# A change to a kernel

A Trainium2 kernel in raw Bass. Each change is traced through the code before it is run; then its result is given, and at the end why.

## The inputs

From the reference program:

~~~python
D_MODEL = 1024
BATCH = 1
SEQ = 512
DEPTH = 2
DEC_BATCH = 8
DEC_SEQ = 1
PAST_LEN = 4096
PAGE_SIZE = 128
N_AB = (DEPTH + 1) // 2
N_C = DEPTH // 2
EPS = 1e-6
D_A = D_MODEL // 2
CONV_W = 31
H_B = 4
D_BV = D_MODEL // 2
D_BK = D_BV // 2
DK_B = D_BK // H_B
DV_B = D_BV // H_B
GATE_RANK = 16
GATE_TAU = 16.0
GLA_CHUNK = 64
D_IN_AB = 2 * D_A + 2 * D_BK + 2 * D_BV + GATE_RANK
H_C = 16
D_NOPE = 64
D_ROPE = 32
D_V = 64
R_Q = 384
R_KV = 256
D_IN_C = R_Q + R_KV + D_ROPE
ROPE_BASE = 10000.0
MLA_SCALE = (D_NOPE + D_ROPE) ** -0.5
Q_BLOCK = 128
H_P = 8
N_KEYS = 128
N_EXPERTS = N_KEYS * N_KEYS
D_KEY = 256
D_HALF = D_KEY // 2
TOPK = 16
PEER_BLOCK = 128
kernel_name = 'hybrid_conv_gla_mla_peer_step'
~~~

The reference program's inputs, by name, type and shape:

~~~text
x_prompt: float32 [1, 512, 1024]
x_sample: float32 [8, 1, 1024]
cache_ckv: float32 [1, 320, 128, 256]
cache_kpe: float32 [1, 320, 128, 32]
state_conv: float32 [1, 8, 30, 512]
state_gla: float32 [1, 8, 4, 64, 128]
page_table: int32 [8, 32]
ab_norm: float32 [1, 1024]
ab_w_in: float32 [1, 1024, 2576]
conv_w: float32 [1, 31, 512]
conv_b: float32 [1, 512]
conv_ln_g: float32 [1, 512]
conv_ln_b: float32 [1, 512]
gla_w_gate: float32 [1, 16, 256]
gla_b_gate: float32 [1, 256]
gla_head_g: float32 [1, 128]
ab_w_out: float32 [1, 1024, 1024]
c_norm: float32 [1, 1024]
c_w_in: float32 [1, 1024, 672]
c_q_norm: float32 [1, 384]
c_kv_norm: float32 [1, 256]
c_w_q_b: float32 [1, 384, 1536]
c_w_uk: float32 [1, 256, 16, 64]
c_w_uv: float32 [1, 256, 16, 64]
c_w_out: float32 [1, 1024, 1024]
ffn_norm: float32 [2, 1024]
peer_w_q: float32 [2, 1024, 2048]
peer_keys: float32 [2, 8, 2, 128, 128]
peer_u: float32 [2, 16384, 1024]
peer_v: float32 [2, 16384, 1024]
final_norm: float32 [1024]
~~~

## The kernel

This version passes the check below. Parts that the changes do not touch are left out, as marked.

~~~python
from contextlib import ExitStack
import numpy as np
import concourse.bass as bass
from concourse import mybir
F32 = mybir.dt.float32
I32 = mybir.dt.int32
U32 = mybir.dt.uint32
ALU = mybir.AluOpType
ACT = mybir.ActivationFunctionType
AX = mybir.AxisListType
D_MODEL, SEQ, DEC_BATCH, PAST_LEN, PAGE = 1024, 512, 8, 4096, 128
EPS = 1e-6
D_A, CONV_W, H_B, D_BV, D_BK, DK_B, DV_B, GATE_RANK = 512, 31, 4, 512, 256, 64, 128, 16
GATE_TAU = 16.0
D_IN_AB = 2 * D_A + 2 * D_BK + 2 * D_BV + GATE_RANK
H_C, D_NOPE, D_ROPE, D_V, R_Q, R_KV = 16, 64, 32, 64, 384, 256
# ... lines 17 to 19 left out
H_P, N_KEYS, D_KEY, D_HALF, TOPK = 8, 128, 256, 128, 16
# ... lines 21 to 23 left out
NT = SEQ // 128
# ... lines 25 to 34 left out
def signals(nc, ctx, prefix):
    made = []
    def done():
# ... lines 38 to 45 left out
K_AT, Q_AT, V_AT = 2 * D_A + D_BK, 2 * D_A, 2 * D_A + 2 * D_BK
PADDED = SEQ + 32
def even_layer(nc, w, out, ident, x_sb):
    with ExitStack() as ctx:
        def sb(name, shape, dt=F32):
            return ctx.enter_context(nc.sbuf_tensor("a_" + name, shape, dt))
# ... lines 52 to 63 left out
        def kDT(c, g):
            at = Q_AT + 256 * (c % 2) + 128 * g
            return w_in[:, c // 2, at:at + 128]
        def state(c, g, rows=slice(0, 128)):
            at = Q_AT + 256 * ((c - 1) % 2) + 128 * g
            return w_in[rows, 4 + (c - 1) // 2, at:at + DV_B]
        s_smp = w_in[:, 4:6, V_AT:V_AT + D_MODEL].rearrange("p g (b v) -> p g b v", b=DEC_BATCH)
# ... lines 71 to 87 left out
        rstd = sb("rstd", [128, NT + 1])
# ... lines 89 to 126 left out
        def by_head(t, c, h):
            at = 512 * (h % 2) + 256 * (c % 2) + 128 * (h // 2)
# ... lines 129 to 142 left out
        ms_act, ms_dve, root_ready, xs_ready, xT_ps, xT_ready = (sem(n) for n in ("ms_act", "ms_dve", "root_ready", "xs_ready", "xT_ps", "xT_ready"))
# ... lines 144 to 152 left out
        conv_ready, conv_smp, mean_ps, xc_ready, sq_ready, var_ps, lnroot_ready, ln_ready, conv_out = (sem(n) for n in (
# ... lines 154 to 188 left out
        def _(pool):
# ... lines 190 to 221 left out
            for g in range(2):
                nc.gpsimd.tensor_tensor(s_smp[:, g], s_smp[:, g], bc(la_smp[:, g, :].unsqueeze(2), [128, DEC_BATCH, DV_B]), ALU.mult).then_inc(s_decayed, 1)
# ... lines 224 to 226 left out
        def _(act):
# ... lines 228 to 232 left out
            for t, spare in ((1, v[:, 0:2, :]), (3, v[:, 2:4, :]), (NT, r[:, 0:2, :])):
                n = rows_of(t)
                act.wait_ge(x_in[t], 16)
                nc.scalar.activation(spare[0:n], x_sb[0:n, t, :].rearrange("p (a b) -> p a b", a=2), ACT.Square, scale=D_MODEL ** -0.5,
                                     accum_out=ms[0:n, t:t + 1]).then_inc(ms_act, 1)
            act.wait_ge(ms_act, 3)
            act.wait_ge(ms_dve, 2)
            nc.scalar.activation(rstd[:], ms[:], ACT.Sqrt, bias=eps[:]).then_inc(root_ready, 1)
# ... lines 241 to 254 left out
            def rows_out(t):
                bank = ps[3 - t % 2]
                act.wait_ge(row_ps, t + 1)
                nc.scalar.copy(v[:, t, :], bank[:, 0:512]).then_inc(row_act, 1)
# ... lines 259 to 266 left out
            def bT_out(t):
                act.wait_ge(bT_ps, t + 1)
                nc.scalar.copy(xT[:, 4:8, cols_of(t)], ps[3][:, 512 * (t % 2):512 * (t % 2) + 512].rearrange("p (c n) -> p c n", c=4)).then_inc(bT_ready, 1)
            act.wait_ge(chan_ps, 1)
            nc.scalar.copy(halves(glow[:]), pair(ps[0])).then_inc(chan_act, 1)
            act.wait_ge(chan_ps, 2)
            nc.scalar.copy(halves(kT[:, 0, 0:TOK]), pair(ps[1])).then_inc(chan_act, 1)
# ... lines 274 to 276 left out
            nc.scalar.activation(absl, absl, ACT.Exp, scale=-1.0).then_inc(act_step, 1)
# ... lines 278 to 280 left out
            nc.scalar.copy(halves(kT[:, 1, 0:TOK]), pair(ps[0])).then_inc(chan_act, 1)
# ... lines 282 to 284 left out
            nc.scalar.mul(halves(qT[:, 0, 0:TOK]), pair(ps[1]), DK_B ** -0.5).then_inc(chan_act, 1)
            level_exp(0)
            act.wait_ge(chan_ps, 5)
            nc.scalar.mul(halves(qT[:, 1, 0:TOK]), pair(ps[2]), DK_B ** -0.5).then_inc(chan_act, 1)
# ... lines 289 to 306 left out
            nc.scalar.copy(qk_cols(0, 2), ps[0][:, :].rearrange("p (a n) -> p a n", a=2)).then_inc(kdt_ready, 1)
            nc.scalar.copy(k_rows[:], ps[1][:, 0:DK_B]).then_inc(krow_ready, 1)
# ... lines 309 to 312 left out
            nc.scalar.copy(v_smp[:], ps[3][:, 0:128]).then_inc(smp_v, 1)
# ... lines 314 to 322 left out
            nc.scalar.copy(u_rows[:], ps[2][0:PAD, 0:512]).then_inc(tail_ready, 1)
            nc.scalar.copy(us_rows[:], ps[2][0:DEC_BATCH, 512:1024]).then_inc(tail_ready, 1)
            bT_out(3)
            act.wait_ge(so_ps, 1)
            nc.scalar.activation(junk[:, 0, :], ps[3][:, 0:128], ACT.Square, scale=DV_B ** -0.5, accum_out=hms[:, NT, 0:1]).then_inc(osq_ready, 1)
# ... lines 328 to 330 left out
            nc.scalar.copy(xT[:, 4:8, SEQ:PADDED], ps[3][:, 512:640].rearrange("p (c n) -> p c n", c=4)).then_inc(bT_ready, 1)
            for b in range(2):
                act.wait_ge(xc_ready, b + 1)
                nc.scalar.activation(xT[:, 0:4, half_of(b)], conv[:, :, half_of(b)], ACT.Square).then_inc(sq_ready, 1)
# ... lines 335 to 337 left out
            for b in range(2):
                act.wait_ge(ln_ready, b + 1)
                for c in range(4):
                    nc.scalar.activation(xT[:, c, half_of(b)], conv[:, c, half_of(b)], ACT.Silu, scale=chan[:, 1, c:c + 1], bias=chan[:, 2, c:c + 1]).then_inc(conv_out, 1)
            act.wait_ge(ys_ps, 1)
            for j in range(4):
                nc.scalar.copy(y_smp[:, 256 * j:256 * j + 256], ps[0][32 * j:32 * j + DEC_BATCH, 0:256]).then_inc(ys_ready, 1)
        @block.vector
        def _(dve):
            steps = [0]
            def step(ins):
# ... lines 349 to 352 left out
            for t in (0, 2):
                dve.wait_ge(x_in[t], 16)
                xv = x_sb[:, t, :].rearrange("p (a b) -> p a b", a=2)
                nc.vector.tensor_tensor_reduce(u[:, 2 * (t // 2):2 * (t // 2) + 2, PAD:PAD + 512], xv, xv, 1.0 / D_MODEL, 0.0, ALU.mult, ALU.add, ms[:, t:t + 1]).then_inc(ms_dve, 1)
            dve.wait_ge(root_ready, 1)
            step(nc.vector.reciprocal(rstd[:], rstd[:]))
            def xT_out(t):
                n = rows_of(t)
                dve.wait_ge(xT_ps, t + 1)
                nc.vector.tensor_tensor(xT[:, :, cols_of(t)], ps[2 + t % 2][:, :].rearrange("p (k n) -> p k n", k=KC)[:, :, 0:n],
                                        bc(norm_col[:].unsqueeze(2), [128, KC, n]), ALU.mult).then_inc(xT_ready, 1)
            dve.wait_ge(norm_in, 48)
            for t in range(NT + 1):
# ... lines 366 to 368 left out
                nc.vector.tensor_scalar(xs[0:n, t % 2, :], x_sb[0:n, t, :], rstd[0:n, t:t + 1], None, ALU.mult).then_inc(xs_ready, 1)
# ... lines 370 to 372 left out
            for g in range(2):
                dve.wait_ge(la_ps, g + 1)
                nc.vector.tensor_scalar(halves(la[:, g, :]), pair(ps[2 + g]), gate_b[:, g:g + 1], None, ALU.add).then_inc(la_in, 1)
# ... lines 376 to 421 left out
            done = {}
            def taps(c0, first, end):
                for i in range(first, end):
                    for c in (c0, c0 + 1):
# ... lines 426 to 428 left out
                        else:
                            dve.wait_ge(conv_ready, done[c])
                            ins = nc.vector.scalar_tensor_tensor(out=conv[:, c, 0:SEQ], in0=u[:, c, i:i + SEQ], scalar=conv_wc[:, c, i:i + 1],
# ... lines 432 to 443 left out
            def next_state(c):
# ... lines 445 to 447 left out
                for g in range(2):
                    for h in range(2):
                        rows = slice(64 * h, 64 * h + 64)
# ... lines 451 to 510 left out
            for g in range(2):
                dve.wait_ge(skv_ps, g + 1)
                dve.wait_ge(s_decayed, g + 1)
                nc.vector.tensor_tensor(s_smp[:, g], s_smp[:, g], ps[2 + g][:, :].rearrange("p (b v) -> p b v", b=DEC_BATCH), ALU.add).then_inc(skv_used, 1)
# ... lines 515 to 517 left out
            nc.vector.tensor_tensor(conv[:, :, SEQ:TOK], conv[:, :, SEQ:TOK], bc(chan[:, 0, :].unsqueeze(2), [128, 4, DEC_BATCH]), ALU.add).then_inc(conv_smp, 1)
# ... lines 519 to 533 left out
            for t in range(NT):
                if t == 3:
                    dve.wait_ge(ys_ready, 4)
                    nc.vector.tensor_tensor(x_sb[0:DEC_BATCH, NT, :], x_sb[0:DEC_BATCH, NT, :], y_smp, ALU.add).then_inc(y_used, 1)
                dve.wait_ge(y_ps, t + 1)
                nc.vector.tensor_tensor(x_sb[:, t, :], x_sb[:, t, :], ps[t][:, :], ALU.add).then_inc(y_used, 1)
        @block.tensor
        def _(pe):
            pe.wait_ge(ident_in, 16)
            for t in range(NT + 1):
                n = rows_of(t)
                pe.wait_ge(xs_ready, t + 1)
                if t >= 2:
                    pe.wait_ge(xT_ready, t - 1)
# ... lines 548 to 550 left out
            pe.wait_ge(xT_ready, NT + 1)
# ... lines 552 to 569 left out
            def gate(c):
# ... lines 571 to 608 left out
            def level(l):
# ... lines 610 to 615 left out
                for cp in range(2):
# ... lines 617 to 619 left out
                    for c in (2 * cp, 2 * cp + 1):
                        for h in range(H_B):
                            rows = slice(64 * (h % 2), 64 * (h % 2) + 64)
# ... lines 623 to 625 left out
            def turn_keys():
# ... lines 627 to 632 left out
                for h in range(H_B):
                    rows = slice(64 * (h % 2), 64 * (h % 2) + 64)
# ... lines 635 to 645 left out
            def outputs(t):
# ... lines 647 to 650 left out
                for h in range(H_B):
                    rows = slice(64 * (h % 2), 64 * (h % 2) + 64)
# ... lines 653 to 656 left out
            def b_transposed(t):
# ... lines 658 to 663 left out
                for c in range(4):
                    at = 512 * (t % 2) + 128 * c
# ... lines 666 to 674 left out
            def sample_outer(g):
# ... lines 676 to 681 left out
                for b in range(2):
                    for h in (2 * g, 2 * g + 1):
                        at, rows = slice(32 * h, 32 * h + DEC_BATCH), slice(64 * (h % 2), 64 * (h % 2) + 64)
# ... lines 685 to 687 left out
            def sample_read():
                pe.wait_ge(skv_used, 2)
                pe.wait_ge(q_own_ready, 2)
                for b in range(DEC_BATCH):
                    for h in range(H_B):
                        rows = slice(64 * (h % 2), 64 * (h % 2) + 64)
# ... lines 694 to 707 left out
            def variance(b):
                pe.wait_ge(sq_ready, b + 1)
# ... lines 710 to 749 left out
            gate(0)
# ... lines 751 to 753 left out
            gate(1)
# ... lines 755 to 768 left out
            gate(2)
            value(2)
            gate(3)
# ... lines 772 to 782 left out
            outputs(3)
            b_transposed(2)
            last_rows()
            b_transposed(3)
            sample_outer(0)
            sample_outer(1)
            out_gla(0)
            sample_read()
            out_gla(1)
            sample_turned()
            mean(0)
            mean(1)
            variance(0)
            variance(1)
            out_gla(2)
            out_conv(0)
            out_conv(1)
            out_gla(3)
# ... lines 801 to 807 stand in the diff
NW = NT * H_P
AHEAD = 2
SMP_AT = NW - H_P
TILE_ENDS = tuple(H_P * t + H_P - AHEAD - 1 for t in range(NT - 1))
SMP_NORM, SMP_FIRST, SMP_SECOND, SMP_ROUTE = 16, 18, 19, 20
def peer_layer(nc, w, layer, ident, x_sb):
    with ExitStack() as ctx:
        def sb(name, shape, dt=F32):
            return ctx.enter_context(nc.sbuf_tensor(f"p{layer}_{name}", shape, dt))
        def psum(name, shape):
            return ctx.enter_context(nc.psum_tensor(f"p{layer}_{name}", shape, F32))
        sem = signals(nc, ctx, f"p{layer}_")
        rows = sb("rows", [128, RING, 2 * D_MODEL])
        w_q = sb("w_q", [128, KC, H_P * D_KEY])
        keysT = sb("keysT", [128, 2 * H_P * N_KEYS])
        gain = sb("gain", [128, D_MODEL])
        eps = sb("eps", [128, 1])
        iota16 = sb("iota16", [128, TOPK])
        spread = sb("spread", [DEC_BATCH, 128])
        own_row = sb("own_row", [128, DEC_BATCH])
        low_half = sb("low_half", [128, 2])
        x_n = sb("x_n", [128, 2, D_MODEL])
# ... lines 830 to 853 stand in the diff
        ex_sum = sb("ex_sum", [128, 1])
# ... lines 855 to 868 stand in the diff
        s_bank = psum("s_bank", [128, 512])
        gain_in, small_in, keys_in, zeroed = sem("gain_in"), sem("small_in"), sem("keys_in"), sem("zeroed")
        w_q_in = [sem("w_q_first"), sem("w_q_second"), sem("w_q_rest")]
        sq_ready, root_ready, inv_ready, xn_ready, xT_ps, xT_ready = (sem(n) for n in ("sq_ready", "root_ready", "inv_ready", "xn_ready", "xT_ps", "xT_ready"))
        smp_sq, smp_root, smp_inv, smp_x, smp_xT_ps, smp_xT, smp_spread, smp_full = (sem(n) for n in (
            "smp_sq", "smp_root", "smp_inv", "smp_x", "smp_xT_ps", "smp_xT", "smp_spread", "smp_full"))
        q_ps, q_ready, qT_ps, qT_ready, s_ps, s_ready, smp_s_ps, smp_s = (sem(n) for n in (
            "q_ps", "q_ready", "qT_ps", "qT_ready", "s_ps", "s_ready", "smp_s_ps", "smp_s"))
        rt, looked, routed, rel_ready, ex_ready, ex_inverse, gates_ready, smp_step = (sem(n) for n in (
            "rt", "looked", "routed", "rel_ready", "ex_ready", "ex_inverse", "gates_ready", "smp_step"))
        rows_in = [sem(f"rows_in{i}") for i in range(RING)]
        dotted, gelud, gated_ready, diag_ready, rows_used, acc_used = (sem(n) for n in ("dotted", "gelud", "gated_ready", "diag_ready", "rows_used", "acc_used"))
        R_STEPS = 18
        block = ctx.enter_context(nc.Block())
        def first_slot(n):
            return TOPK * n + (H_P if n >= SMP_AT else 0)
        SMP_SLOT = TOPK * SMP_AT
        def route_no(m):
            return m + (m >= SMP_ROUTE + AHEAD)
        SMP_ROUTE_NO = SMP_ROUTE + AHEAD
        def query_no(m):
            return m + (m > SMP_FIRST + AHEAD) + (m > SMP_SECOND + AHEAD)
        def smp_query_no(u):
            return (SMP_FIRST, SMP_SECOND)[u] + AHEAD + 1 + u
        @block.sync
        def _(sp):
            sp.dma_start(gain[:], w["ffn_norm"][layer:layer + 1, :].to_broadcast([128, D_MODEL])).then_inc(gain_in, 16)
            for heads, arrived in (((0, 1), w_q_in[0]), ((1, 2), w_q_in[1]), ((2, H_P), w_q_in[2])):
# ... lines 897 to 906 left out
        def _(pool):
            nc.gpsimd.memset(eps[:], EPS).then_inc(zeroed, 1)
            nc.gpsimd.memset(xT_smp[:], 0.0).then_inc(zeroed, 1)
            def gather(slot, at):
                if slot >= RING:
                    pool.wait_ge(rows_used, slot - RING + 1)
                nc.gpsimd.indirect_dma_start(out=rows[:, slot % RING, :], out_offset=None, in_=w[f"peer_uv{layer}"],
                                             in_offset=bass.IndirectOffsetOnAxis(ap=at, axis=0)).then_inc(rows_in[slot % RING], 16)
            for n in range(NW):
                if n == SMP_AT:
                    pool.wait_ge(smp_step, 6)
                    for k in range(H_P):
                        gather(SMP_SLOT + k, smp_ids[:, k:k + 1])
                pool.wait_ge(routed, route_no(n) + 1)
                for k in range(TOPK):
                    gather(first_slot(n) + k, ids[:, n % (AHEAD + 1), k:k + 1])
        @block.scalar
        def _(act):
            def mean_square(t):
# ... lines 926 to 933 stand in the diff
                act.wait_ge(xT_ps, t + 1)
# ... lines 935 to 941 stand in the diff
                act.wait_ge(smp_xT_ps, 1)
                src = turn[:, :].rearrange("p (k n) -> p k n", k=KC)[:, :, 0:DEC_BATCH]
                for u in range(2):
                    for twin in range(2):
                        at = DEC_BATCH * u + 16 * twin
                        nc.scalar.copy(xT_smp[:, u, :, at:at + DEC_BATCH], src).then_inc(smp_xT, 1)
            def smp_spread_out():
                act.wait_ge(smp_spread, 1)
                nc.scalar.copy(x_smp[:], turn[:, :]).then_inc(smp_full, 1)
            def q_out(i):
                act.wait_ge(q_ps, i + 1)
                nc.scalar.copy(q_rows[:], q_bank[:, 0:D_KEY]).then_inc(q_ready, 1)
            def qT_out(i, dst):
                act.wait_ge(qT_ps, i + 1)
                nc.scalar.copy(dst, q_bank[:, 256:512].rearrange("p (c n) -> p c n", c=2)).then_inc(qT_ready, 1)
            def s_out(m):
                act.wait_ge(s_ps, m + 1)
                if m:
                    act.wait_ge(routed, route_no(m - 1) + 1)
# ... lines 961 to 967 stand in the diff
                    act.wait_ge(gates_ready, r)
                nc.scalar.activation(ex[:], rel[:], ACT.Exp, accum_out=ex_sum[:]).then_inc(ex_ready, 1)
            def weigh(slot, gate, unit=ident, n=128):
                i = slot // GROUP
                for j in range(GROUP):
                    k = slot + j
                    act.wait_ge(dotted, k + 1)
                    nc.scalar.activation(acts[:, i % 4, j:j + 1], dots[:, i % 4, j:j + 1], ACT.Gelu).then_inc(gelud, 1)
# ... lines 976 to 984 stand in the diff
            act.wait_ge(zeroed, 2)
            mean_square(0)
            xT_out(0)
            q_out(0)
            qT_out(0, qT[:])
            s_out(0)
            q_out(1)
            qT_out(1, qT[:])
            exps(0)
            s_out(1)
            exps(1)
            for n in range(NW):
                m = n + AHEAD
                i = first_slot(n) // GROUP
                if n == SMP_AT:
                    act.wait_ge(smp_step, 6)
                    for g in range(H_P // GROUP):
                        weigh(SMP_SLOT + GROUP * g, smp_gates[:, GROUP * g:GROUP * g + GROUP], own_row, DEC_BATCH)
                if n in TILE_ENDS:
                    mean_square(n // H_P + 1)
# ... lines 1005 to 1008 left out
                act.wait_ge(gates_ready, route_no(n) + 1)
# ... lines 1010 to 1024 left out
                if n == SMP_FIRST or n == SMP_SECOND:
                    q_out(smp_query_no(n - SMP_FIRST))
                gelu(i + 5)
                if n == SMP_FIRST or n == SMP_SECOND:
                    qT_out(smp_query_no(n - SMP_FIRST), qT_smp[:, n - SMP_FIRST])
                if n in TILE_ENDS:
                    xT_out(n // H_P + 1)
                gelu(i + 6)
                if m < NW:
                    exps(route_no(m))
                gelu(i + 7)
                if n == SMP_SECOND:
                    smp_s_out()
        @block.vector
        def _(dve):
            def normalise(t):
                dve.wait_ge(root_ready, t + 1)
                nc.vector.reciprocal(rstd[:], rstd[:]).then_inc(inv_ready, 1)
# ... lines 1043 to 1045 left out
                nc.vector.scalar_tensor_tensor(out=x_n[:, t % 2, :], in0=x_sb[:, t, :], scalar=rstd[:], in1=gain[:], op0=ALU.mult, op1=ALU.mult).then_inc(xn_ready, 1)
            def smp_normalise():
                dve.wait_ge(smp_root, 1)
                nc.vector.reciprocal(rstd[0:DEC_BATCH, :], rstd[0:DEC_BATCH, :]).then_inc(smp_inv, 1)
                dve.wait_ge(smp_inv, 1)
                nc.vector.scalar_tensor_tensor(out=x_smp[0:DEC_BATCH, :], in0=x_sb[0:DEC_BATCH, NT, :], scalar=rstd[0:DEC_BATCH, :], in1=gain[0:DEC_BATCH, :],
                                               op0=ALU.mult, op1=ALU.mult).then_inc(smp_x, 1)
            def first8(r, src):
                for c in range(2):
                    nc.vector.max(top[:, c, 0:8], src[:, c, :]).then_inc(rt, 1)
                for c in range(2):
                    dve.wait_ge(rt, r * R_STEPS + 1 + c)
                    nc.vector.max_index(topi[:, c, 0:8], top[:, c, 0:8], src[:, c, :]).then_inc(rt, 1)
                for c in range(2):
                    nc.vector.match_replace(s2[:, c, :], top[:, c, 0:8], src[:, c, :], NEG).then_inc(rt, 1)
            def next8(r):
                for c in range(2):
                    dve.wait_ge(rt, r * R_STEPS + 5 + c)
                    nc.vector.max(top[:, c, 8:16], s2[:, c, :]).then_inc(rt, 1)
                for c in range(2):
# ... lines 1066 to 1078 stand in the diff
                nc.vector.max(best[:, 8:16], c2flat).then_inc(rt, 1)
                dve.wait_ge(rt, r * R_STEPS + 16)
                nc.vector.max_index(besti[:, 8:16], best[:, 8:16], c2flat).then_inc(rt, 1)
                nc.vector.tensor_scalar(rel[:], best[:], best[:, 0:1], None, ALU.subtract).then_inc(rel_ready, 1)
            def lookup(r, dst):
                dve.wait_ge(rt, r * R_STEPS + 17)
                nc.vector.tensor_scalar(split[:, 0, :], besti[:], 4, None, ALU.logical_shift_right)
                nc.vector.tensor_scalar(split[:, 1, :], besti[:], 15, None, ALU.bitwise_and).then_inc(rt, 1)
                dve.wait_ge(rt, r * R_STEPS + 18)
                nc.vector.tensor_copy(splitf[:], split[:]).then_inc(looked, 1)
                dve.wait_ge(looked, 4 * r + 1)
                nc.vector.tensor_tensor(hit[:].rearrange("p c k j -> p (c k) j"), bc(splitf[:].rearrange("p c k -> p (c k)").unsqueeze(2), [128, 2 * TOPK, TOPK]),
                                        bc(iota16[:].unsqueeze(1), [128, 2 * TOPK, TOPK]), ALU.is_equal).then_inc(looked, 1)
                dve.wait_ge(looked, 4 * r + 2)
                nc.vector.tensor_tensor(hit[:], hit[:], bc(topf[:].unsqueeze(2), [128, 2, TOPK, TOPK]), ALU.mult).then_inc(looked, 1)
                dve.wait_ge(looked, 4 * r + 3)
                nc.vector.tensor_reduce(sel[:].rearrange("p c k -> p (c k)"), hit[:].rearrange("p c k j -> p (c k) j"), AX.X, ALU.add).then_inc(looked, 1)
                dve.wait_ge(looked, 4 * r + 4)
                nc.vector.scalar_tensor_tensor(out=dst, in0=sel[:, 0, :], scalar=float(N_KEYS), in1=sel[:, 1, :], op0=ALU.mult, op1=ALU.add).then_inc(routed, 1)
            def softmax(r, dst):
                dve.wait_ge(ex_ready, r + 1)
                nc.vector.reciprocal(ex_inv[:], ex_sum[:]).then_inc(ex_inverse, 1)
                dve.wait_ge(ex_inverse, r + 1)
                nc.vector.tensor_scalar(dst, ex[:], ex_inv[:], None, ALU.mult).then_inc(gates_ready, 1)
            def smp_slots():
                dve.wait_ge(routed, SMP_ROUTE_NO + 1)
                dve.wait_ge(gates_ready, SMP_ROUTE_NO + 1)
                for i, dst in ((0, smp_ids), (1, smp_gates)):
                    nc.vector.tensor_scalar(smp_low[:, i, :], smp_pick[:, i, 0:H_P], low_half[:, 0:1], None, ALU.mult).then_inc(smp_step, 1)
                dve.wait_ge(smp_step, 2)
                for i, dst in ((0, smp_ids), (1, smp_gates)):
                    nc.vector.scalar_tensor_tensor(out=dst[:], in0=smp_pick[:, i, H_P:TOPK], scalar=low_half[:, 1:2], in1=smp_low[:, i, :], op0=ALU.mult, op1=ALU.add).then_inc(smp_step, 2)
            def dot(slot, x):
                for j in range(GROUP):
                    k = slot + j
                    dve.wait_ge(rows_in[k % RING], 16 * (k // RING + 1))
                    nc.vector.tensor_tensor_reduce(rows[:, k % RING, 0:D_MODEL], rows[:, k % RING, 0:D_MODEL], x, 1.0, 0.0,
                                                   ALU.mult, ALU.add, dots[:, slot // GROUP % 4, j:j + 1]).then_inc(dotted, 1)
            def add_to_x(done, t):
                n = rows_of(t)
                dve.wait_ge(rows_used, (128, 256, 384, 392, 520)[done])
                nc.vector.tensor_tensor(x_sb[0:n, t, :], x_sb[0:n, t, :], acc[done % 2][0:n, :], ALU.add).then_inc(acc_used, 1)
            def sample_slots():
                for g in range(H_P // GROUP):
                    slot = SMP_SLOT + GROUP * g
                    if g == 0:
                        dve.wait_ge(smp_full, 1)
                        dve.wait_ge(smp_step, 6)
                    dot(slot, x_smp[:])
                    if g == 2:
                        add_to_x(2, 2)
            dve.wait_ge(gain_in, 16)
            normalise(0)
            dve.wait_ge(small_in, 64)
            for m in range(AHEAD):
                dve.wait_ge(s_ready, m + 1)
                first8(m, s)
                next8(m)
                pairs(m)
                lookup(m, ids[:, m, :])
                softmax(m, gates[:, m, :])
            for n in range(NW):
                m, t = n + AHEAD, n // H_P
# ... lines 1142 to 1144 left out
                if n % H_P == 0:
                    dve.wait_ge(xn_ready, t + 1)
                for g in range(GROUPS):
                    slot = first_slot(n) + GROUP * g
                    dot(slot, x)
# ... lines 1150 to 1153 left out
                    if g == 1 and n in (H_P, 2 * H_P):
# ... lines 1155 to 1157 left out
                    if n == SMP_ROUTE:
                        r = SMP_ROUTE_NO
                        if g == 0:
                            dve.wait_ge(smp_s, 1)
                            first8(r, s_smp)
# ... lines 1163 to 1166 left out
                        if g == 3:
                            lookup(r, smp_pick[:, 0, :])
                        if g == 4:
                            softmax(r, smp_pick[:, 1, :])
                            smp_slots()
                    if m < NW:
                        late = n == SMP_ROUTE
                        if g == 3 + late:
                            dve.wait_ge(s_ready, m + 1)
                            first8(route_no(m), s)
                        if g == 4 + late:
                            next8(route_no(m))
                        if g == 5 + late:
                            pairs(route_no(m))
                        if g == 6 + late:
                            lookup(route_no(m), ids[:, m % (AHEAD + 1), :])
                if m < NW:
                    softmax(route_no(m), gates[:, m % (AHEAD + 1), :])
            add_to_x(4, NT - 1)
        @block.tensor
        def _(pe):
            def transpose_x(t):
                pe.wait_ge(xn_ready, t + 1)
                if t:
                    pe.wait_ge(xT_ready, t)
                if t == NT - 1:
                    pe.wait_ge(smp_full, 1)
                for k in range(KC):
                    last = nc.tensor.transpose(turn[:, 128 * k:128 * k + 128], x_n[:, t % 2, 128 * k:128 * k + 128], ident[:])
                last.then_inc(xT_ps, 1)
            def smp_transpose_x():
                pe.wait_ge(smp_x, 1)
                pe.wait_ge(xT_ready, SMP_NORM // H_P + 1)
                for k in range(KC):
                    last = nc.tensor.transpose(turn[:, 128 * k:128 * k + DEC_BATCH], x_smp[0:DEC_BATCH, 128 * k:128 * k + 128], ident[0:DEC_BATCH, 0:DEC_BATCH])
                last.then_inc(smp_xT_ps, 1)
            def smp_spread_x():
                pe.wait_ge(smp_xT, 4)
                for b in range(2):
                    last = nc.tensor.matmul(turn[:, 512 * b:512 * b + 512], spread[:], x_smp[0:DEC_BATCH, 512 * b:512 * b + 512], start=True, stop=True)
                last.then_inc(smp_spread, 1)
            def queries(m):
                t, h = divmod(m, H_P)
                pe.wait_ge(xT_ready, t + 1)
# ... lines 1211 to 1216 left out
            def smp_queries(u):
                pe.wait_ge(smp_xT, 4)
                pe.wait_ge(qT_ready, smp_query_no(u))
                for k in range(KC):
                    for j in range(4):
                        at = D_KEY * (4 * u + j)
                        last = nc.tensor.matmul(q_bank[32 * j:32 * j + 32, 0:D_KEY], xT_smp[:, u, k, :], w_q[:, k, at:at + D_KEY], start=(k == 0), stop=(k == KC - 1))
# ... lines 1224 to 1229 left out
            def scores(m):
                h = m % H_P
# ... lines 1232 to 1235 left out
                if m == SMP_SECOND + AHEAD + 1:
                    pe.wait_ge(smp_s, 1)
                pe.wait_ge(qT_ready, query_no(m) + 1)
                for c in range(2):
                    at = N_KEYS * (2 * h + c)
                    last = nc.tensor.matmul(s_bank[:, 128 * c:128 * c + 128], qT[:, c, :], keysT[:, at:at + N_KEYS], start=True, stop=True)
                last.then_inc(s_ps, 1)
            def smp_scores():
                pe.wait_ge(s_ready, SMP_SECOND + AHEAD + 1)
                pe.wait_ge(qT_ready, smp_query_no(1) + 1)
                for c in range(2):
                    for u in range(2):
                        for j in range(4):
                            at = N_KEYS * (2 * (4 * u + j) + c)
                            last = nc.tensor.matmul(s_bank[32 * j:32 * j + 32, 128 * c:128 * c + 128], qT_smp[:, u, c, 32 * j:32 * j + 32], keysT[:, at:at + N_KEYS],
                                                    start=(u == 0), stop=(u == 1))
                last.then_inc(smp_s_ps, 1)
            def experts(slot, done, n, first, end):
                if first and done >= 2:
                    pe.wait_ge(acc_used, done - 1)
                for j in range(GROUP):
# ... lines 1257 to 1263 stand in the diff
            for m in range(AHEAD):
                queries(m)
                transpose_q(query_no(m))
                scores(m)
            for n in range(NW):
                m, t = n + AHEAD, n // H_P
                done = t + (t == NT - 1)
                if n == SMP_AT:
                    for g in range(H_P // GROUP):
                        experts(SMP_SLOT + GROUP * g, 3, DEC_BATCH, g == 0, g == H_P // GROUP - 1)
                if m < NW:
                    queries(m)
                for g in range(GROUPS):
                    experts(first_slot(n) + GROUP * g, done, 128, n % H_P == 0 and g == 0, n % H_P == H_P - 1 and g == GROUPS - 1)
                    if g == 0 and m < NW:
                        transpose_q(query_no(m))
                    if g == 1 and m < NW:
# ... lines 1281 to 1287 left out
                    if g == 2 and n in (SMP_FIRST, SMP_SECOND):
                        smp_queries(n - SMP_FIRST)
                    if g == 4 and n in (SMP_FIRST, SMP_SECOND):
                        transpose_q(smp_query_no(n - SMP_FIRST))
                    if g == 6 and n == SMP_SECOND:
                        smp_scores()
def latent_projections(nc, w, out, ident, x_sb, smp):
    with ExitStack() as ctx:
        def sb(name, shape, dt=F32):
            return ctx.enter_context(nc.sbuf_tensor("c_" + name, shape, dt))
# ... lines 1298 to 1300 left out
        arena = sb("arena", [128, N_IN + 4 * D_MODEL])
        w_in = arena[:, 0:N_IN].rearrange("p (k n) -> p k n", k=KC)
        xs = arena[:, N_IN:N_IN + 2 * D_MODEL].rearrange("p (b n) -> p b n", b=2)
        xT = arena[:, N_IN + 2 * D_MODEL:N_IN + 4 * D_MODEL].rearrange("p (b k n) -> p b k n", b=2, k=KC)
        w_out = arena[:, 0:KC * D_MODEL].rearrange("p (k n) -> p k n", k=KC)
# ... lines 1306 to 1318 left out
        rstd = sb("rstd", [128, 2])
# ... lines 1320 to 1342 left out
        consts, sq_ready, root_ready, inv_ready, xs_ready, xT_ps, xT_ready, z_ps = (sem(n) for n in (
# ... lines 1344 to 1385 left out
        def _(act):
            def mean_square(t):
# ... lines 1388 to 1391 left out
                nc.scalar.activation(xs[0:n, t % 2, :], x_sb[0:n, t, :], ACT.Square, scale=D_MODEL ** -0.5, accum_out=rstd[0:n, t % 2:t % 2 + 1]).then_inc(sq_ready, 1)
                act.wait_ge(sq_ready, t + 1)
                nc.scalar.activation(rstd[0:n, t % 2:t % 2 + 1], rstd[0:n, t % 2:t % 2 + 1], ACT.Sqrt, bias=eps[0:n, :]).then_inc(root_ready, 1)
            def latent_squares(t):
# ... lines 1396 to 1400 left out
                nc.scalar.activation(junk[0:n, 512:512 + R_KV], z_at(t)[0:n, 512:512 + R_KV], ACT.Square, scale=R_KV ** -0.5, accum_out=rstd2[0:n, t % 2, 1:2]).then_inc(zsq_ready, 1)
                act.wait_ge(zsq_ready, t + 1)
                nc.scalar.activation(rstd2[0:n, t % 2, :], rstd2[0:n, t % 2, :], ACT.Sqrt, bias=eps[0:n, :]).then_inc(zroot_ready, 1)
            def latent_out(t):
                act.wait_ge(latT_ps, t + 1)
                lat, rope = ps[1][:, 512:768].rearrange("p (c n) -> p c n", c=2), ps[1][:, 768:896]
                if t == NT:
                    nc.scalar.copy(smp["ckvT"][:], lat[:, :, 0:DEC_BATCH])
                    nc.scalar.copy(smp["kpeT"][:], rope[0:32, 0:DEC_BATCH]).then_inc(rope_copied, 2)
                    return
                nc.scalar.copy(ckvT[:, :, cols_of(t)], lat).then_inc(ckvT_ready, 1)
                by_parity = kT[:].rearrange("p (a o) n -> p o a n", o=2)
                nc.scalar.copy(by_parity[64:128, 0, :, cols_of(t)], bc(rope[64:128].unsqueeze(1), [64, H_C // 2, 128])).then_inc(rope_copied, 1)
                nc.scalar.copy(by_parity[0:64, 1, :, cols_of(t)], bc(rope[0:64].unsqueeze(1), [64, H_C // 2, 128])).then_inc(rope_copied, 1)
            def v_out(t):
                act.wait_ge(v_ps, t + 1)
                nc.scalar.copy(v[:, t, :], ps[1][:, :]).then_inc(v_ready, 1)
            def k_out(g):
                act.wait_ge(k_ps, g + 1)
                nc.scalar.copy(kT[64:128, 4 * g + 1:4 * g + 4:2, :], k_at(g)[64:128, :].rearrange("p (a n) -> p a n", a=2)).then_inc(k_odd, 1)
            def exps(i):
# ... lines 1422 to 1425 left out
                nc.scalar.activation(sm[:, i % 3, 0:keys], sm[:, i % 3, 0:keys], ACT.Exp, scale=-1.0, bias=low[:, i % 3:i % 3 + 1], accum_out=sums[:, i % 3:i % 3 + 1]).then_inc(e_ready, 1)
            def weights_out(i):
# ... lines 1428 to 1431 left out
                nc.scalar.copy(pT[:, h % 2, 0:t + 1, cols_of(t)], pT_at[i % 2][:, 0:128 * (t + 1)].rearrange("p (b n) -> p b n", n=128)).then_inc(pT_ready, 1)
# ... lines 1433 to 1458 left out
            nc.scalar.copy(smp["qn2"][:], bc(qs[:, :, 0:64].unsqueeze(2), [128, 4, 2, 64])).then_inc(qn_out, 1)
# ... lines 1460 to 1465 left out
        def _(dve):
            def scale_rows(t):
                n = rows_of(t)
                dve.wait_ge(root_ready, t + 1)
                nc.vector.reciprocal(rstd[0:n, t % 2:t % 2 + 1], rstd[0:n, t % 2:t % 2 + 1]).then_inc(inv_ready, 1)
                dve.wait_ge(inv_ready, t + 1)
                nc.vector.tensor_scalar(xs[0:n, t % 2, :], x_sb[0:n, t, :], rstd[0:n, t % 2:t % 2 + 1], None, ALU.mult).then_inc(xs_ready, 1)
            def turn_in(t):
# ... lines 1474 to 1477 left out
                nc.vector.tensor_tensor(xT[:, t % 2, :, 0:n], ps[3][:, :].rearrange("p (k n) -> p k n", k=KC)[:, :, 0:n], bc(norm_col[:].unsqueeze(2), [128, KC, n]), ALU.mult).then_inc(xT_ready, 1)
            def latents(t):
# ... lines 1480 to 1494 left out
                nc.vector.tensor_tensor(kz[0:n, b], bc(rot[0:n, 0, :].unsqueeze(1), [n, 4, D_ROPE]), bc(rot[0:n, 1, :].unsqueeze(1), [n, 4, D_ROPE]), ALU.add).then_inc(lat_ready, 1)
# ... lines 1496 to 1503 left out
            def sample_rope():
# ... lines 1505 to 1510 left out
                nc.vector.tensor_tensor(smp["qp4"][:], bc(rot_q[:, 0].unsqueeze(2), [128, 4, 4, D_ROPE]), bc(rot_q[:, 1].unsqueeze(2), [128, 4, 4, D_ROPE]), ALU.add).then_inc(qp_step, 1)
# ... lines 1512 to 1516 left out
            def masked_max(i):
# ... lines 1518 to 1521 left out
                nc.vector.tensor_tensor_reduce(sm[:, i % 3, 0:keys], s_at[i % 3][:, 0:keys], mask[:, SEQ - keys:SEQ], -MLA_SCALE, 3.0e38,
                                               ALU.add, ALU.min, low[:, i % 3:i % 3 + 1]).then_inc(max_ready, 1)
# ... lines 1524 to 1573 left out
            for t in range(NT):
                dve.wait_ge(y_ps, t + 1)
                nc.vector.tensor_tensor(x_sb[:, t, :], x_sb[:, t, :], ps[t % 2][:, :], ALU.add).then_inc(y_used, 1)
        @block.tensor
        def _(pe):
            def turn_rows(t):
                n = rows_of(t)
                pe.wait_ge(xs_ready, t + 1)
                if t:
                    pe.wait_ge(xT_ready, t)
# ... lines 1584 to 1586 left out
            def project(t):
                n = rows_of(t)
                pe.wait_ge(xT_ready, t + 1)
# ... lines 1590 to 1613 left out
            def keys_of(g):
                pe.wait_ge(wuk_in, 16)
                pe.wait_ge(ckvT_ready, NT)
                if g == 0:
                    pe.wait_ge(xT_ready, NT + 1)
# ... lines 1619 to 1668 left out
            def weighted(h):
# ... lines 1670 to 1674 left out
                rows = slice(64 * (h % 2), 64 * (h % 2) + 64)
# ... lines 1676 to 1729 left out
def latent_sample(nc, w, ident, x_sb, smp):
    B, NQ = DEC_BATCH, 4
# ... lines 1732 to 1737 left out
    KEYS = NQ * 128
    TURNS = G + 2
    CKV_BUFS = 6
    with ExitStack() as ctx:
        def sb(name, shape, dt=F32):
            return ctx.enter_context(nc.sbuf_tensor("d_" + name, shape, dt))
# ... lines 1744 to 1757 left out
        def latent(b, slot, c=None):
            at, n = (R_KV * (slot % KEYS_8), R_KV) if c is None else (R_KV * (slot % KEYS_8) + 128 * c, 128)
# ... lines 1760 to 1783 left out
        turn = [ctx.enter_context(nc.psum_tensor(f"d_turn{i}", [128, 1024], F32)) for i in range(2)]
        s_bank = ctx.enter_context(nc.psum_tensor("d_s", [128, 2 * KEYS], F32))
# ... lines 1786 to 1842 left out
        def _(act):
            act.wait_ge(qnT_ps, 1)
            for odd in range(2):
                rows = slice(64 * odd, 64 * odd + 64)
                nc.scalar.copy(qnT[rows].rearrange("p (i j) b -> p i j b", j=2),
                               turn[1][rows, 512:1024].rearrange("p (i j o n) -> p o i j n", i=4, j=2, o=2)[:, odd, :, :, 0:B]).then_inc(qnT_ready, 1)
            act.wait_ge(ql_ps, 1)
            for twin in range(2):
                for odd in range(2):
                    nc.scalar.copy(qlT[:, :, :, H_C * twin:H_C * twin + H_C].rearrange("p c b (a o) -> p o c a b", o=2)[:, odd],
                                   turn[0][:, 512 * odd:512 * odd + 128].rearrange("p (c a b) -> p c a b", c=2, a=8)).then_inc(ql_ready, 1)
# ... lines 1854 to 1886 left out
        def _(dve):
# ... lines 1888 to 1894 left out
            for twin in range(2):
                at = slice(H_C * twin, H_C * twin + H_C)
# ... lines 1897 to 1955 left out
        def _(pe):
# ... lines 1957 to 1967 left out
            for h in range(H_C):
                rows = slice(64 * (h % 2), 64 * (h % 2) + 64)
                for c in range(2):
                    at = 512 * (h % 2) + 64 * c + 8 * (h // 2)
# ... lines 1972 to 1989 left out
            def turn_rope(b):
                turn_free(KPE, b)
                for g in range(G):
                    if g % 2 == 0:
                        pe.wait_ge(past_in[b % BUFS][g // 2], 16 * (b // BUFS + 1))
                    at = KEYS_8 * R_KV + 128 * (g % 2)
# ... lines 1996 to 2004 left out
            def scores(b, half):
# ... lines 2006 to 2013 left out
                for a in range(NQ):
                    for j in range(4):
                        at = KEYS * half + 128 * a
# ... lines 2017 to 2041 left out
            def weighted(b):
# ... lines 2043 to 2046 left out
                for q in range(G):
                    for j in range(4):
                        slot = NQ * (4 * (q // 4) + j) + q % 4
# ... lines 2050 to 2092 left out
            for h in range(H_C):
                rows = slice(64 * (h % 2), 64 * (h % 2) + 64)
# ... lines 2095 to 2103 left out
def sample_buffers(nc, ctx):
    def sb(name, shape):
        return ctx.enter_context(nc.sbuf_tensor("smp_" + name, shape, F32))
    return {"ckv": sb("ckv", [128, R_KV]), "ckvT": sb("ckvT", [128, 2, DEC_BATCH]), "kpeT": sb("kpeT", [32, DEC_BATCH]),
            "qn2": sb("qn2", [128, 4, 2, D_NOPE]), "qp4": sb("qp4", [128, 4, 4, D_ROPE])}
def final_norm(nc, w, out, x_sb):
    with ExitStack() as ctx:
        gain = ctx.enter_context(nc.sbuf_tensor("f_gain", [128, D_MODEL], F32))
        eps = ctx.enter_context(nc.sbuf_tensor("f_eps", [128, 1], F32))
        sq = ctx.enter_context(nc.sbuf_tensor("f_sq", [128, D_MODEL], F32))
        rstd = ctx.enter_context(nc.sbuf_tensor("f_rstd", [128, NT + 1], F32))
        sem = signals(nc, ctx, "f_")
        gain_in, eps_set, sq_ready, root_ready, inv_ready, y_ready, y_out = (sem(n) for n in (
# ... lines 2117 to 2180 left out
def laid_out(a):
# ... lines 2182 to 2189 left out
    def low_rows(g):
        rows = np.zeros((4, 32, D_BK), g.dtype)
# ... lines 2192 to 2210 left out
def program(nc, w, out):
    with ExitStack() as ctx:
        ident = ctx.enter_context(nc.sbuf_tensor("ident", [128, 128], F32))
        x_sb = ctx.enter_context(nc.sbuf_tensor("x_sb", [128, NT + 1, D_MODEL], F32))
# ... lines 2215 to 2233 left out
    arrays.update((k, a) for k, a in constants().items() if k in _USED)
    arrays.update((k, f()) for k, f in laid_out({n: np.asarray(a) for n, a in inputs.items()}).items() if k in _USED)
# ... lines 2236 to 2241 left out
~~~

## The check

Each version is built for the chip and then run in the instruction-level simulator with its race detector on. The run must end, and the outputs must be finite and agree with the reference within bounds. A version can fail by a data race, a semaphore race, a deadlock, NaN or inf, wrong values, a read of memory that it has not written, or a refusal by the build. The simulator fills memory that was never written with NaN and refuses most reads of bytes that still belong to an earlier tile.

## Change 1, to the kernel above

~~~diff
--- before.py
+++ after.py
@@ -801,7 +801,7 @@
             out_conv(2)
             out_sample()
             out_conv(3)
-RING = 8
+RING = 10
 GROUP = 2
 GROUPS = TOPK // GROUP
 NEG = -3.0e38
@@ -830,24 +830,22 @@
         x_smp = sb("x_smp", [128, D_MODEL])
         xT = sb("xT", [128, KC, 128])
         xT_smp = sb("xT_smp", [128, 2, KC, 32])
-        sq = sb("sq", [128, D_MODEL])
         rstd = sb("rstd", [128, 1])
         qT = sb("qT", [128, 2, 128])
         qT_smp = sb("qT_smp", [128, 2, 2, 128])
         q_rows = sb("q_rows", [128, D_KEY])
         s = sb("s", [128, 2, N_KEYS])
-        s_smp = sb("s_smp", [128, 2, N_KEYS])
-        s2 = sb("s2", [128, 2, N_KEYS])
         top = sb("top", [128, 2, TOPK])
         topi = sb("topi", [128, 2, TOPK], U32)
         topf = sb("topf", [128, 2, TOPK])
         cand = sb("cand", [128, TOPK, TOPK])
-        cand2 = sb("cand2", [128, TOPK, TOPK])
         best = sb("best", [128, TOPK])
         besti = sb("besti", [128, TOPK], U32)
         split = sb("split", [128, 2, TOPK], U32)
         splitf = sb("splitf", [128, 2, TOPK])
         hit = sb("hit", [128, 2, TOPK, TOPK])
+        s2 = cand[:].rearrange("p a b -> p (a b)").rearrange("p (c n) -> p c n", c=2)
+        s_smp, cand2 = hit[:, 0].rearrange("p a b -> p (a b)").rearrange("p (c n) -> p c n", c=2), hit[:, 1]
         sel = sb("sel", [128, 2, TOPK])
         rel = sb("rel", [128, TOPK])
         ex = sb("ex", [128, TOPK])
@@ -855,14 +853,13 @@
         ex_inv = sb("ex_inv", [128, 1])
         ids = sb("ids", [128, AHEAD + 1, TOPK], U32)
         gates = sb("gates", [128, AHEAD + 1, TOPK])
-        smp_pick = sb("smp_pick", [128, 2, TOPK])
-        smp_low = sb("smp_low", [128, 2, H_P])
+        smp_pick, smp_low = cand[:, 0:2, :], cand[:, 2, :].rearrange("p (i h) -> p i h", i=2)
         smp_ids = sb("smp_ids", [128, H_P], U32)
         smp_gates = sb("smp_gates", [128, H_P])
         dots = sb("dots", [128, 4, GROUP])
         acts = sb("acts", [128, 4, GROUP])
         gated = sb("gated", [128, 4, GROUP])
-        diag = sb("diag", [128, 4, GROUP, 128])
+        diag = sb("diag", [128, 3, GROUP, 128])
         acc = [psum("acc0", [128, D_MODEL]), psum("acc1", [128, D_MODEL])]
         turn = psum("turn", [128, D_MODEL])
         q_bank = psum("q_bank", [128, 512])
@@ -926,8 +923,11 @@
                 if t:
                     act.wait_ge(xn_ready, t)
                 if t == NT - 1:
+                    act.wait_ge(smp_full, 1)
                     act.wait_ge(smp_x, 1)
-                nc.scalar.activation(sq[:], x_sb[:, t, :], ACT.Square, scale=D_MODEL ** -0.5, accum_out=rstd[:]).then_inc(sq_ready, 1)
+                elif t:
+                    act.wait_ge(xT_ready, t)
+                nc.scalar.activation(turn[:, :], x_sb[:, t, :], ACT.Square, scale=D_MODEL ** -0.5, accum_out=rstd[:]).then_inc(sq_ready, 1)
                 act.wait_ge(sq_ready, t + 1)
                 nc.scalar.activation(rstd[:], rstd[:], ACT.Sqrt, bias=eps[:]).then_inc(root_ready, 1)
             def xT_out(t):
@@ -935,7 +935,7 @@
                 nc.scalar.copy(xT[:], turn[:, :].rearrange("p (k n) -> p k n", k=KC)).then_inc(xT_ready, 1)
             def smp_mean_square():
                 act.wait_ge(xn_ready, SMP_NORM // H_P + 1)
-                nc.scalar.activation(sq[0:DEC_BATCH, :], x_sb[0:DEC_BATCH, NT, :], ACT.Square, scale=D_MODEL ** -0.5, accum_out=rstd[0:DEC_BATCH, :]).then_inc(smp_sq, 1)
+                nc.scalar.activation(turn[0:DEC_BATCH, :], x_sb[0:DEC_BATCH, NT, :], ACT.Square, scale=D_MODEL ** -0.5, accum_out=rstd[0:DEC_BATCH, :]).then_inc(smp_sq, 1)
                 act.wait_ge(smp_sq, 1)
                 nc.scalar.activation(rstd[0:DEC_BATCH, :], rstd[0:DEC_BATCH, :], ACT.Sqrt, bias=eps[0:DEC_BATCH, :]).then_inc(smp_root, 1)
             def smp_xT_out():
@@ -961,7 +961,8 @@
                 nc.scalar.copy(s[:].rearrange("p c n -> p (c n)"), s_bank[:, 0:256]).then_inc(s_ready, 1)
             def smp_s_out():
                 act.wait_ge(smp_s_ps, 1)
-                nc.scalar.copy(s_smp[:].rearrange("p c n -> p (c n)"), s_bank[:, 0:256]).then_inc(smp_s, 1)
+                act.wait_ge(routed, route_no(SMP_SECOND + AHEAD) + 1)
+                nc.scalar.copy(s_smp.rearrange("p c n -> p (c n)"), s_bank[:, 0:256]).then_inc(smp_s, 1)
             def exps(r):
                 act.wait_ge(rel_ready, r + 1)
                 if r:
@@ -976,9 +977,9 @@
                     act.wait_ge(gelud, k + 1)
                     nc.scalar.mul(gated[:, i % 4, j:j + 1], acts[:, i % 4, j:j + 1], gate[:, j:j + 1]).then_inc(gated_ready, 1)
                     act.wait_ge(gated_ready, k + 1)
-                    if i >= 4:
-                        act.wait_ge(rows_used, k - 4 * GROUP + 1)
-                    nc.scalar.mul(diag[:, i % 4, j, 0:n], unit[:], gated[:, i % 4, j:j + 1]).then_inc(diag_ready, 1)
+                    if i >= 3:
+                        act.wait_ge(rows_used, k - 3 * GROUP + 1)
+                    nc.scalar.mul(diag[:, i % 3, j, 0:n], unit[:], gated[:, i % 4, j:j + 1]).then_inc(diag_ready, 1)
             def gelu(i):
                 n, k = divmod(GROUP * i - (H_P if GROUP * i >= SMP_SLOT else 0), TOPK)
                 weigh(GROUP * i, gates[:, n % (AHEAD + 1), k:k + GROUP])
@@ -1066,13 +1067,13 @@
                     dve.wait_ge(rt, r * R_STEPS + 7 + c)
                     nc.vector.max_index(topi[:, c, 8:16], top[:, c, 8:16], s2[:, c, :]).then_inc(rt, 1)
             def pairs(r):
+                dve.wait_ge(rt, r * R_STEPS + 10)
                 nc.vector.tensor_tensor(cand[:], bc(top[:, 0, :].unsqueeze(2), [128, TOPK, TOPK]), bc(top[:, 1, :].unsqueeze(1), [128, TOPK, TOPK]), ALU.add).then_inc(rt, 1)
-                dve.wait_ge(rt, r * R_STEPS + 10)
                 nc.vector.tensor_copy(topf[:], topi[:]).then_inc(rt, 1)
                 dve.wait_ge(rt, r * R_STEPS + 11)
                 nc.vector.max(best[:, 0:8], cand[:]).then_inc(rt, 1)
                 dve.wait_ge(rt, r * R_STEPS + 13)
-                cflat, c2flat = cand[:].rearrange("p a b -> p (a b)"), cand2[:].rearrange("p a b -> p (a b)")
+                cflat, c2flat = cand[:].rearrange("p a b -> p (a b)"), cand2.rearrange("p a b -> p (a b)")
                 nc.vector.max_index(besti[:, 0:8], best[:, 0:8], cflat).then_inc(rt, 1)
                 nc.vector.match_replace(c2flat, best[:, 0:8], cflat, NEG).then_inc(rt, 1)
                 dve.wait_ge(rt, r * R_STEPS + 15)
@@ -1257,7 +1258,7 @@
                     pe.wait_ge(diag_ready, slot + j + 1)
                     for b in range(2):
                         at = slice(512 * b, 512 * b + 512)
-                        last = nc.tensor.matmul(acc[done % 2][0:n, at], diag[:, slot // GROUP % 4, j, 0:n], rows[:, (slot + j) % RING, D_MODEL + 512 * b:D_MODEL + 512 * b + 512],
+                        last = nc.tensor.matmul(acc[done % 2][0:n, at], diag[:, slot // GROUP % 3, j, 0:n], rows[:, (slot + j) % RING, D_MODEL + 512 * b:D_MODEL + 512 * b + 512],
                                                 start=(first and j == 0), stop=(end and j == GROUP - 1))
                     last.then_inc(rows_used, 1)
             transpose_x(0)
~~~

### Trace

1. The hunks, in order.
 - `RING` 8 → 10: `rows`, `rows_in`, the gather wait, the slot index.
 - Buffers: `sq`, `s_smp`, `s2`, `cand2`, `smp_pick`, `smp_low` lose their own storage. `s2` lies on `cand`, `s_smp` on `hit[:, 0]`, `cand2` on `hit[:, 1]`, and `smp_pick` and `smp_low` on `cand` rows 0 to 2. `diag` goes from 4 to 3 groups.
 - `mean_square`: the square goes to PSUM `turn`, with waits on `smp_full` or `xT_ready`.
 - `smp_mean_square`: the square goes to `turn[0:DEC_BATCH, :]`.
 - `smp_s_out`: a new wait on `routed`.
 - `weigh`: `i >= 3`, `k - 3 * GROUP + 1`, `i % 3`.
 - `pairs`: the wait for `rt` 10 moves above the `cand` write.
 - `experts`: `% 3`.

2. Space. Bytes per partition: `ident` 512, `x_sb` 20480, `rows` 81920, `w_q` 65536, `keysT` 8192, `gain` 4096, five small constants 620, `x_n` 8192, `x_smp` 4096, `xT` 4096, `xT_smp` 2048, `qT` 1024, `qT_smp` 2048, `q_rows` 1024, `s` 1024, `cand` 1024, `hit` 2048, `diag` 3072. The remaining small tiles are about 1580. The sum is about 212632, against about 208 KiB, which the Trainium skill gives as usable on trn2. It fits, but tightly, if nothing else is live; the scope of the `smp_` buffers is in left-out lines.

3. `turn` as scratch. Could PE still be writing it? For t = 1 and 2, `act.wait_ge(xT_ready, t)` follows `xT_out(t-1)`, which waited for `xT_ps`. For t = 3, `smp_full` follows the last copy out of `turn`. The next PE write, `transpose_x(t)`, waits for `xn_ready`, which follows `root_ready` and so the square. Closed. ScalarE may write fp32 to PSUM.

4. `smp_mean_square` (SMP_NORM 16) waits only for `xn_ready` 3, while the read of `turn` in `xT_out(2)` happened at n = 13. ACT passed `exps(16)` at n = 14; that needs `scores(16)`, issued on PE after `queries(16)` waited for `xT_ready` 3. The read is finished. `smp_transpose_x` waits for `smp_x`, which comes after the square.

5. `s2` on `cand`. `rt` counts per route: max 1-2, max_index 3-4, match_replace 5-6, max 7-8, max_index 9-10, add 11, copy 12, max 13, max_index 14, match_replace 15, max 16, max_index 17, split 18. The moved wait for 10 holds the `cand` write until the last `s2` reader is done. The next route's match_replace into `cand` comes after the waits for 15 and 17. Both close.

6. `cand2` on `hit[:, 1]`: `pairs` writes it after the preceding `lookup` waited for `looked` 4r+4, and `lookup` rewrites `hit` after `rt` 17 and 18. `s_smp` on `hit[:, 0]`: `route_no(21)` = 21, so ACT waits for `routed` 22, the end of `lookup(21)` at n = 19, g = 6. DVE touches `hit` next at n = 20, after `dve.wait_ge(smp_s, 1)`. No cycle: DVE reaches that lookup before the g = 7 dots, which ACT has already needed for `gelu(i + 7)`.

7. `smp_pick` on `cand`: at n = 20, g = 4, `smp_slots()` reads it, then `first8(23, s)` writes `s2`. Is the read finished? `first8` waits for `rt` 23*18+1 and +2, raised by later DVE instructions on its in-order queue, before match_replace is issued. Closed.

8. `diag` with 3 groups: slot k reuses the place of slot k-6 and waits for `rows_used` k-5, so slot k-6 has been consumed. `gelu(i + 5)` needs PE group 2 and `gelu(i + 7)` needs group 4; in the printed order of the sample queries PE gets there. The order of the first five `gelu` calls lies partly in left-out lines.

9. `RING` 10: what else counted on 8? The gather of slot k waits for `rows_used` ≥ `slot - RING + 1`, formerly k-7 and now k-9. `dot` waits only for `dve.wait_ge(rows_in[k % RING], 16 * (k // RING + 1))`, then writes `dots[:, slot // GROUP % 4, j:j + 1]`. `dots` is still `[128, 4, GROUP]`, 8 places, so slot k overwrites slot k-8. The reader is ACT: `nc.scalar.activation(acts[:, i % 4, j:j + 1], dots[:, i % 4, j:j + 1], ACT.Gelu)`.

10. Before: the gather of k needed `rows_used` k-7, so slot k-8 was through PE, hence its diag, hence its Gelu. The ring ordered the reuse of `dots`. After: `rows_used` k-9 covers only slots up to k-10. Nothing in `dot` says that the Gelus of k-9 and k-8 have run.

11. Does another DVE wait close it? Early: slot 8 at n = 0, g = 4 follows the wait for `s_ready` 3 at g = 3, which may cover Gelu 0. Slot 16 follows `softmax(2)`, whose `ex_ready` comes after `gelu(6)`. Slot 22 (n = 1, g = 3) overwrites slot 14, read in `gelu(7)`, which ACT issues after `exps`; `dot` precedes the `s_ready` wait at g = 3, and the ring gives `rows_used` ≥ 13, slots 0 to 12. No printed line orders it.

12. Late trip: n = 31, `first_slot` = 496 + 8 = 504. Here `m < NW` is false, so no route, softmax or `s_ready` wait runs. Slot 514 writes `dots` group 257 % 4 = 1, last used by slot 506 (253 % 4 = 1). Its gather waited for `rows_used` 505, slots 0 to 504. The Gelu of 506 on ACT is unordered against the DVE write of 514. The `dot` body is printed whole, and the same gap holds for slot after slot there.

13. The reverse chains for `acts` and `gated` stay on ACT, where the waits for `gelud` and `gated_ready` cover the older slots. `ids` and `gates` with `AHEAD + 1` places hold: before either is rewritten in trip n, DVE has waited for a slot of n whose gather needed `rows_used` past all of n-1.

14. Weighing: the aliases, `turn` and `diag` are ordered by printed lines. Space is tight but fits on the printed tiles. The `dots` ring of 8 no longer has the rows ring to guard it, and the missing edge exists on every schedule for a race detector. The forecast is a data race on `dots` between DVE's accumulator write and ACT's Gelu read.

Verdict before the run: it fails with a data race (chance of passing: 7 in 100).

### Result

The version failed with a data race.

~~~text
RaceCondition: Single-core race (core 0)
WRITE(p0_dots) without proper synchronization with prior op READ(p0_dots) which is Activation instruction #127, but this WRITE is only synchronized with Activation instructions through #126.
Prior Instruction I-3849 : ACT Activation wait:S[p0_dotted]>=7 out=[dt.float32@p0_acts_set+6:[[8, 128], [1, 1]]] in=[dt.float32@p0_dots_set+6:[[8, 128], [1, 1]], 0, 1, 0] func=ActivationFunctionType.Gelu  update:S[p0_gelud]++1
Current Instruction I-7993 : DVE TENSOR_TENSOR_REDUCE wait:S[p0_rows_in4]>=32 out=[dt.float32@p0_rows_set+8192:[[20480, 128], [1, 1024]], dt.float32@p0_dots_set+6:[[8, 128], [1, 1]]] in=[dt.float32@p0_rows_set+8192:[[20480, 128], [1, 1024]], dt.float32@p0_x_n_set:[[2048, 128], [1, 1024]], 0, 1] isa_opcode=174 verify=True op_name=TENSOR_TENSOR_REDUCE rd1_en=True subdim=0 shape=CustomDveShape.TTSS imm2=0.0 row=1 perf_max=0 stateful=False 
~~~

## Trying a fix

Steps 9 and 10 found it. `rows_in4` ≥ 32 makes the DVE write slot 14, and `dotted` ≥ 7 makes the Gelu read slot 6; both use `dots` element 6. `dot` needs `gelud` ≥ k-7 before it writes slot k, whatever `RING` is.

~~~diff
--- before.py
+++ after.py
@@ -1114,4 +1114,6 @@
                     k = slot + j
                     dve.wait_ge(rows_in[k % RING], 16 * (k // RING + 1))
+                    if k >= 4 * GROUP:
+                        dve.wait_ge(gelud, k - 4 * GROUP + 1)
                     nc.vector.tensor_tensor_reduce(rows[:, k % RING, 0:D_MODEL], rows[:, k % RING, 0:D_MODEL], x, 1.0, 0.0,
                                                    ALU.mult, ALU.add, dots[:, slot // GROUP % 4, j:j + 1]).then_inc(dotted, 1)
~~~

The Gelu of slot k-8 raises `gelud` to k-7, so the new wait orders that read before the write of slot k, sample slots included. ACT waits for each `gelud` count before it issues the next Gelu, so later increments are ordered. No space is added. A deadlock is unlikely, since the ring of 8 already required slot k-8 to be through PE. A fault hidden in the aliases or in left-out lines is the remaining risk. Chance of passing: 88 in 100.

The patched version passed the check.

The pass bears out the missing order on `dots` as the fault and shows no second one in the simulator; the patched version was not run on a chip. The wait cures the fault and takes back no line of the change. What it gives up is run-ahead: `dot` stays at most 8 slots ahead of the Gelu, though gathers may still use all 10 places of `rows`. No other printed place needs the same mend.

## Why change 1 failed

The deciding rule comes from the code: a place in `dots` may be rewritten only after the Gelu that read it. Either a wait on that Gelu or some other chain must order the two. With `RING = 8` the chain was the gather's wait for `rows_used` >= k-7: slot k-8 was through PE, and so its Gelu was over.

A chip would be exposed too: the Trainium skill's architecture page calls engines independent and unsynced access to the same memory a real hazard. A dot overwritten before its Gelu reads it would give a wrong weight in `gated`; this was not run.

The trace in hindsight. Steps 9 and 10 decided it, and both hold.

The pair in the message falls at n = 0, g = 7. Step 11 passed from slot 8 to slots 16 and 22 without trying it; its slot 22 over 14 and step 12's slot 514 over 506 follow the same arithmetic, but the first run stopped before them.

The patched version keeps the aliases, `turn` and `diag` hunks, so the doubts of steps 2 to 8 are settled for the check. Step 2 rested on left-out scopes, step 4 on the left-out place of the call of `smp_mean_square`, step 8 partly on the left-out `gelu` order, and step 11's "may cover" for slot 8 on the left-out lines around the calls of `gelu` and `s_out`.

To carry over. When a ring is lengthened, list every smaller ring indexed by the same slot count and recompute which earlier slot the longer ring's wait still covers before each reuse.
